# A change to a kernel

A Trainium2 kernel in Tile for eight cores. Each change is traced through the code before it is run; then its result is given, and at the end why.

## The inputs

From the reference program:

~~~python
D_MODEL = 2048
BATCH = 1
SEQ = 256
DEPTH = 2
N_A_LAYERS = DEPTH // 2
N_B_LAYERS = DEPTH - N_A_LAYERS
CONV_WIDTH = 31
CONV_DIM = D_MODEL
HEAD_DIM = 128
N_HEADS = D_MODEL // HEAD_DIM
ATTN_DIM = N_HEADS * HEAD_DIM
DILATED_GROUPS = ((128, 1), (512, 4), (2048, 16))
N_GROUPS = len(DILATED_GROUPS)
BLOCK = 128
N_BUCKETS = 32
MAX_EXACT = N_BUCKETS // 2
MAX_DISTANCE = 2048
EPS = 1e-6
kernel_name = "yoco_conformer_dilated_hybrid"
_drawn_inputs = setup_float32
def setup_float32(seed: int = 0) -> dict:
    key = jax.random.key(0)
    ks = jax.random.split(key, 16)
    f32 = jnp.float32
    D, E = D_MODEL, CONV_DIM
    nrm = lambda k, shape, scale: jax.random.normal(k, shape, f32) * scale
    return {
        "x": nrm(ks[0], (BATCH, SEQ, D), 1.0),
        "a_norm": 1.0 + nrm(ks[1], (N_A_LAYERS, D), 0.02),
        "a_w_in": nrm(ks[2], (N_A_LAYERS, D, 3 * E), D ** -0.5),
        "a_conv_w": nrm(ks[3], (N_A_LAYERS, CONV_WIDTH, E), CONV_WIDTH ** -0.5),
        "a_conv_b": nrm(ks[4], (N_A_LAYERS, E), 0.02),
        "a_ln_g": 1.0 + nrm(ks[5], (N_A_LAYERS, E), 0.02),
        "a_ln_b": nrm(ks[6], (N_A_LAYERS, E), 0.02),
        "a_w_out": nrm(ks[7], (N_A_LAYERS, E, D), E ** -0.5),
        "kv_norm": 1.0 + nrm(ks[8], (D,), 0.02),
        "w_kv": nrm(ks[9], (D, 2 * N_GROUPS * ATTN_DIM), D ** -0.5),
        "b_norm": 1.0 + nrm(ks[10], (N_B_LAYERS, D), 0.02),
        "b_w_in": nrm(ks[11], (N_B_LAYERS, D, (N_GROUPS + 1) * ATTN_DIM), D ** -0.5),
        "b_w_out": nrm(ks[12], (N_B_LAYERS, ATTN_DIM, D), ATTN_DIM ** -0.5),
        "rel_bias": nrm(ks[13], (N_BUCKETS, N_HEADS), 0.2),
        "final_norm": 1.0 + nrm(ks[14], (D,), 0.02),
    }
def setup_float32(seed=0):
    import zlib
    import numpy as np
    out = dict(_drawn_inputs(seed))
    spreads = {}
    factors = {'a_norm': 5.271,
     'a_conv_b': 3.67,
     'a_ln_g': 6.616,
     'a_ln_b': 7.917,
     'kv_norm': 8.0,
     'b_norm': 8.0,
     'rel_bias': 3.376,
     'final_norm': 2.785}
    for name, (base, spread) in spreads.items():
        noise = np.random.default_rng([zlib.crc32(name.encode()), seed]).standard_normal(out[name].shape)
        drawn = base * np.exp(spread * noise) if base else spread * noise
        out[name] = __import__('jax').numpy.asarray(drawn.astype(out[name].dtype))
    for name, factor in factors.items():
        out[name] = (out[name] * factor).astype(out[name].dtype)
    return out
def setup_inputs():
    return {k: jnp.asarray(v).astype(jnp.bfloat16) for k, v in setup_float32(0).items()}
~~~

## The kernel

This version passes the check below. Parts that the changes do not touch are left out, as marked.

~~~python
import math
import ml_dtypes
import numpy as np
from concourse import bass, mybir
BF = mybir.dt.bfloat16
HF = mybir.dt.float16
F32 = mybir.dt.float32
ACT = mybir.ActivationFunctionType
ALU = mybir.AluOpType
AX = mybir.AxisListType
ENG = mybir.EngineType
D = 2048
S = 256
KT = 16
TAPS = 31
PAD = TAPS - 1
EPS = 1e-6
HD = 128
NG = 3
NEG = -1.0e30
GROUP = [list(range(8))]
ALL = ("core_a", "core_b", "hbm")
# ... lines 23 to 35 left out
def _bucket(d):
    if d < 16:
        return d
    v = np.float32(math.log(d / 16.0) / math.log(2048 / 16) * 16)
    return min(16 + int(v), 31)
def _tables():
    onehot = np.zeros((32, 384), np.float32)
    mask = np.zeros((2, NG, 384), np.float32)
    for x in range(384):
        d = 255 - x
        if d >= 0:
            onehot[_bucket(d), x] = 1.0
        for g, (win, dil) in enumerate(((128, 1), (512, 4), (2048, 16))):
            ok = d >= 0 and d % dil == 0 and d // dil <= win // dil
            mask[:, g, x] = 0.0 if ok else NEG
    return onehot, mask
def kernel(tc, ins, outs):
# ... lines 53 to 57 left out
    with (
        tc.tile_pool(name="cst", bufs=1) as cst,
        tc.tile_pool(name="wts", bufs=8) as wts,
        tc.tile_pool(name="act", bufs=1) as sb,
        tc.tile_pool(name="tmp", bufs=2) as tmp,
        tc.tile_pool(name="drm", bufs=1, space=bass.MemoryType.DRAM) as drm,
        tc.tile_pool(name="ps", bufs=3, space=bass.MemoryType.PSUM) as ps,
        tc.tile_pool(name="psb", bufs=2, space=bass.MemoryType.PSUM) as psb,
        tc.tile_pool(name="pso", bufs=1, space=bass.MemoryType.PSUM) as pso,
    ):
        st_all = sb.tile([8, 2, 2, 256], BF, name="st_all")
        y_all = sb.tile([128, 2, 8, 2, 128], HF, name="y_all")
        ss_all = sb.tile([8, 2, 2, 128], BF, name="ss_all")
        xk_all = sb.tile([128, 2, 8, 2, 128], HF, name="xk_all")
        xb_all = sb.tile([128, 2, 8, 2, 128], HF, name="xb_all")
        o_all = y_all
        f_all = xk_all[:].rearrange("p h r c f -> p h r (c f)").bitcast(BF)
        fs_all = sb.tile([128, 2, 8, 2], F32, name="fs_all")
# ... lines 76 to 82 left out
        ):
            sems = list(cc.sems)
            def bcast(out_ap, in_ap, pattern):
                sem = sems.pop(0)
                inc = cc.remote_dma_broadcast_einops(out_ap, in_ap, remote_sem=sem, repeat=pattern)
                trig = cc.last_trigger
                cc.wait_inc(sem, inc, acquire=[out_ap])
                return trig
            def after(inst, dep):
                tc.add_manual_dep(
                    inst.ins,
                    dep.ins.name,
                    mybir.DependencyInfo(mybir.DependencyClass.Sync, mybir.DependencyReason.DATA),
                    reason="dma pacing",
                )
            g = nc.gpsimd
            rows = cst.tile([16, 128], BF, name="rows")
            rows_c = cst.tile([64, 128], BF, name="rows_c")
            pid = nc.sync.partition_id()
            x_d = ins["x"].rearrange("o (t p) d -> p (o t) d", p=128)
            xin = [tmp.tile([128, D], BF, tag="xs", bufs=3, name="xin%d" % h) for h in range(2)]
# ... lines 104 to 106 left out
            rows_p = cst.tile([16, 128], BF, name="rows_p")
            nc.vector.memset(rows_p[:], 0.0)
            def wload(name, view, parts=2, dep=None):
                t = wts.tile([128, KT, 256], BF, tag="w", name=name)
                v = view.rearrange("(k p) e -> p k e", p=128)
                n = KT // parts
                for i in range(parts):
                    di = nc.sync.dma_start(out=t[:, i * n:(i + 1) * n, :], in_=v[:, i * n:(i + 1) * n, :])
                    if dep is not None:
                        after(di, dep)
                return t
            def colsl(w, part):
                return w[:, bass.ds(pid * 256 + part * D, 256)]
            class Halves:
                def __init__(self, name, view):
                    self.t = wts.tile([128, KT, 256], BF, tag="w", name=name)
                    self.v = view.rearrange("(k p) e -> p k e", p=128)
                def __getitem__(self, i):
                    return self.t[i]
                def load(self, i, dep=None, parts=2):
                    n = KT // parts
                    di = nc.sync.dma_start(out=self.t[:, i * n:(i + 1) * n, :], in_=self.v[:, i * n:(i + 1) * n, :])
                    if dep is not None:
                        after(di, dep)
            a_w = ins["a_w_in"][0]
            w_b = Halves("w_b", colsl(a_w, 1))
            w_b.load(0, parts=4)
            nc.sync.dma_start(out=rows[0:16, :], in_=ins["a_norm"][0, :].rearrange("(k p) -> k p", p=128))
            nc.scalar.dma_start(out=rows_c[0:62, :], in_=ins["a_conv_w"][0].rearrange("i (c p) -> (i c) p", p=128))
            for i in range(1, 4):
                w_b.load(i, parts=4)
            w_a = wload("w_a", colsl(a_w, 0), 4)
            for i, nm in enumerate(("a_conv_b", "a_ln_g", "a_ln_b", "kv_norm", "b_norm")):
# ... lines 140 to 144 left out
            idb = cst.tile([128, 128], BF, name="idb")
# ... lines 146 to 149 left out
            idf = cst.tile([128, 128], F32, name="idf")
            g.tensor_copy(idf[:], idb[:])
            xr = sb.tile([128, 2, 256], BF, name="xr")
            nc.sync.dma_start(out=xr[:], in_=ins["x"][:, :, bass.ds(pid * 256, 256)].rearrange("o (t p) d -> p (o t) d", p=128))
            oh = cst.tile([32, 384], BF, name="oh")
            nc.sync.dma_start(out=oh[:], in_=oh_d[:, :])
            rb = cst.tile([32, 2], BF, name="rb")
            nc.sync.dma_start(out=rb[:], in_=ins["rel_bias"][:, :])
            mk = cst.tile([2 * NG, 384], F32, name="mk")
            nc.sync.dma_start(out=mk[:], in_=mask_d.rearrange("a b f -> (a b) f"))
            gf = cst.tile([128, 256], BF, name="gf")
            nc.sync.dma_start(out=gf[:], in_=ins["final_norm"][:].partition_broadcast(128))
            jrev = cst.tile([128, 128], BF, name="jrev")
            nc.sync.dma_start(out=jrev[:], in_=jrev_d[:, :])
            w_oa = wts.tile([128, KT, 256], BF, tag="w", name="w_oa")
            oa_v = ins["a_w_out"][0].rearrange("(k p) e -> p k e", p=128)
            nc.sync.dma_start(out=w_oa[:, 0:8, :], in_=oa_v[:, 0:8, :])
            w_kv = ins["w_kv"]
            w_v = [Halves("w_v%d" % i, colsl(w_kv, 2 * i + 1)) for i in range(NG)]
            idh = cst.tile([128, 128], HF, name="idh")
            g.tensor_copy(idh[:], idf[:])
            wz_t = cst.tile([128, 512], BF, name="wz_t")
            nc.vector.memset(wz_t[:], 0.0)
            epsb = cst.tile([128, 1], F32, name="epsb")
            nc.vector.memset(epsb[:], EPS)
            mean_c = cst.tile([128, 1], BF, name="mean_c")
            nc.vector.memset(mean_c[:], 1.0 / D)
            mean_h = cst.tile([128, 1], HF, name="mean_h")
            nc.vector.memset(mean_h[:], 1.0 / D)
            ones8 = cst.tile([8, 128], BF, name="ones8")
            nc.vector.memset(ones8[:], 1.0)
            onesb = cst.tile([128, 128], BF, name="onesb")
            nc.vector.memset(onesb[:], 1.0)
            sc_bc = sb.tile([128, 2, 256], F32, name="sc_bc")
            rbA = sb.tile([128, 2, 128], F32, name="rbA")
            sci_tok = sb.tile([128, 2], F32, name="sci_tok")
            pw = pso.tile([128, 512], F32, tag="po", name="pw")
            def warm(n, m):
                for i in range(n):
                    nc.tensor.matmul(pw[:, 0:m], wz_t[:, 0:128], wz_t[:, 0:m], start=True, stop=True)
            warm(8, 512)
            def rstd_from(out, ms, tmp_tile):
                nc.scalar.activation(tmp_tile, ms, ACT.Ln, bias=epsb[:], scale=1.0)
                nc.scalar.activation(out, tmp_tile, ACT.Exp, scale=-0.5)
            def sg1(e, in_, **kw):
                nc.scalar.activation(e, in_, ACT.Exp, scale=-1.0, **kw)
            def sg2(e):
                nc.vector.tensor_scalar(e, e, 1e18, 1.0, ALU.min, ALU.add)
            def sg3(e):
                nc.scalar.activation(e, e, ACT.Ln)
                nc.scalar.activation(e, e, ACT.Exp, scale=-1.0)
            def sigmoid(e, in_):
                sg1(e, in_)
                sg2(e)
                sg3(e)
            prm_a = cst.tile([128, 96], F32, name="prm_a")
            prm = cst.tile([128, 16], F32, name="prm")
            hT = sb.tile([128, 2, KT, 128], HF, tag="hT", name="hT")
            rss = []
            xss = []
            def x_sq(h, ssa, q, on_act, cs=None):
                cs = cs or slice(q * 512, (q + 1) * 512)
                sq = tmp.tile([128, 512], BF, tag="sqj%d" % on_act, name="sq")[:, 0:cs.stop - cs.start]
                if on_act:
                    nc.scalar.activation(sq, xin[h][:, cs], ACT.Square, scale=D ** -0.5, accum_out=ssa[:, q:q + 1])
                else:
                    nc.vector.scalar_tensor_tensor(
                        sq, xin[h][:, cs], 1.0 / D, xin[h][:, cs], ALU.mult, ALU.mult, accum_out=ssa[:, q:q + 1]
                    )
            def x_rs(h, ssa):
                ss = tmp.tile([128, 1], F32, tag="ss", name="ss")
                nc.vector.reduce_sum(ss[:], ssa[:], axis=AX.X)
                rs = tmp.tile([128, 1], F32, tag="rs", name="rs")
                rstd_from(rs[:], ss[:], ss[:])
                rss.append(rs)
                return rs
            def x_diag(rs):
                dd = tmp.tile([128, 2, 128], BF, tag="dd", name="dd")
                nc.vector.tensor_scalar(dd[:, 0, :], idf[:], rs[:], None, ALU.mult)
                nc.vector.scalar_tensor_tensor(dd[:, 1, :], idf[:], rs[:], dd[:, 0, :], ALU.mult, ALU.subtract)
                return dd
            def x_scale(h):
                rs = rss[h]
                sc = tmp.tile([128, 2], F32, tag="sc", name="sc")
                nc.vector.tensor_scalar(sc[:, 0:1], rs[:], 1.0, None, ALU.min)
                nc.vector.reciprocal(sc[:, 1:2], sc[:, 0:1])
                nc.vector.tensor_copy(sci_tok[:, h:h + 1], sc[:, 1:2])
            def x_xs(h, qs, on_act=()):
                xs, rs = xss[h], rss[h]
                for q in qs:
                    cs = slice(q * 512, (q + 1) * 512)
                    if q in on_act:
                        nc.scalar.mul(xs[:, cs], xin[h][:, cs], rs[:])
                    else:
                        nc.vector.tensor_scalar(xs[:, cs], xin[h][:, cs], rs[:], None, ALU.mult)
            def x_tr(h, qs, on_act=(), big=(), late=False):
                for q in qs:
                    if q in big:
                        pt = psb.tile([128, 4, 4, 128], HF, tag="big", name="pt")[:, 0]
                    else:
                        pt = ps.tile([128, 4, 128], HF, tag="pj", name="pt")
                    for j in range(4):
                        k = q * 4 + j
                        nc.tensor.transpose(pt[:, j, :], xss[h][:, k * 128:(k + 1) * 128], idh[:])
                    def ev(q=q, pt=pt):
                        if q in on_act:
                            for j in range(4):
                                k = q * 4 + j
                                nc.scalar.mul(hT[:, h, k, :], pt[:, j, :], prm_a[:, k:k + 1])
                        else:
                            nc.vector.tensor_tensor(
                                hT[:, h, q * 4:q * 4 + 4, :],
                                pt[:, 0:4, :],
                                prm_a[:, q * 4:q * 4 + 4].unsqueeze(2).to_broadcast([128, 4, 128]),
                                ALU.mult,
                            )
                    if late:
                        return ev
                    ev()
            dg = cst.tile([128, 2, TAPS, 128], BF, name="dg")
            pa = ps.tile([128, 512], BF, tag="pj", name="pa")
# ... lines 271 to 273 left out
            ssa0 = tmp.tile([128, 5], F32, tag="ssa0", bufs=1, name="ssa0")
# ... lines 275 to 282 left out
            xss.append(tmp.tile([128, D], HF, tag="xs", bufs=3, name="xs0"))
            x_xs(0, (0, 2, 1, 3), (2,))
            NGT = (TAPS - 1) // 2
            gs = cst.tile([128, NGT, 2], F32, name="gs")
# ... lines 287 to 292 left out
            dgs = cst.tile([128, 2, NGT, 128], HF, name="dgs")
            ssa1 = tmp.tile([128, 4], F32, tag="ssa", name="ssa")
            def pool_diag(out, src, n):
                g.affine_select(
                    out=out,
                    in_=src.unsqueeze(2).to_broadcast([128, n, 128]),
                    compare_op=ALU.is_equal,
                    fill=0.0,
                    base=0,
                    pattern=[[0, n], [-1, 128]],
                    channel_multiplier=1,
                )
            def dve_diag(k, n):
                nc.vector.tensor_tensor(
                    dgs[:, 0, k:k + n, :],
                    idb[:].unsqueeze(1).to_broadcast([128, n, 128]),
                    gs[:, k:k + n, 0:1].to_broadcast([128, n, 128]),
                    ALU.mult,
                )
# ... lines 312 to 315 left out
            def tr0(pool, tag, ks, n, groups):
                pt = pool.tile([128, n, 128], HF, tag=tag, name="pt")
# ... lines 318 to 339 left out
            u = sb.tile([128, 2, PAD + S], HF, name="u")
            nc.vector.memset(u[:, :, 0:PAD], 0.0)
            us = sb.tile([128, 2, (PAD + S) // 2], HF, name="us")
            nc.vector.memset(us[:, :, 0:PAD // 2], 0.0)
            dve_diag(3, 4)
            def newA():
                return ps.tile([128, 2, 128], F32, tag="pj", name="pA")
            def projA(p, w, h, ks=range(KT)):
                ks = list(ks)
                for k in ks:
                    for ct in range(2):
                        nc.tensor.matmul(
                            p[:, ct, :],
                            w[:, k, ct * 128:(ct + 1) * 128],
                            hT[:, h, k, :],
                            start=(k == 0 and ct == 0),
                            stop=(k == KT - 1 and ct == 1),
                        )
            def newE():
                return tmp.tile([128, 2, 128], F32, tag="eb", bufs=3, name="e")
            def u_mul(h, p, sg):
                for ct in range(2):
                    nc.vector.tensor_tensor(
                        u[:, ct, PAD + h * 128:PAD + (h + 1) * 128], p[ct][:, ct, :], sg[:, ct, :], ALU.mult
                    )
            c_sb = sb.tile([128, 2, 2, 128], HF, name="c_sb")
            csq = sb.tile([128, 2, 2, 128], BF, name="csq")
            trig = {}
            marks = {}
            cb = lambda ct: prm[:, 0 + ct:1 + ct]
            lg = lambda ct: prm[:, 2 + ct:3 + ct]
            lb = lambda ct: prm[:, 4 + ct:5 + ct]
            gk = lambda ct: prm[:, 6 + ct:7 + ct]
            gb = lambda ct: prm[:, 8 + ct:9 + ct]
            nlb = lambda ct: prm[:, 10 + ct:11 + ct]
            def params():
                pr = ps.tile([128, 512], BF, tag="pj", name="pr")
                nc.tensor.transpose(pr[:, 0:16], rows_p[:], idb[0:16, 0:16])
                nc.vector.tensor_copy(prm[:], pr[:, 0:16])
                nc.vector.tensor_scalar(prm[:, 10:12], prm[:, 4:6], -1.0, None, ALU.mult)
            def us_add(h):
                lo = (PAD + h * 128) // 2
                v = u[:].rearrange("p c (m t) -> p c m t", t=2)
                nc.vector.tensor_tensor(
                    us[:, :, lo:lo + 64], v[:, :, lo:lo + 64, 0], v[:, :, lo:lo + 64, 1], ALU.add
                )
            def conv(h, ct):
                p = ps.tile([128, 512], F32, tag="pj", name="pc")
                for i in range(TAPS):
                    nc.tensor.matmul(
                        p[:, 0:128],
                        dg[:, ct, i, :],
                        u[:, ct, h * 128 + i:h * 128 + i + 128],
                        start=(i == 0),
                        stop=(i == TAPS - 1),
                    )
                nc.vector.tensor_scalar(c_sb[:, h, ct, :], p[:, 0:128], cb(ct), None, ALU.add)
                nc.scalar.activation(csq[:, h, ct, :], p[:, 0:128], ACT.Square, bias=cb(ct))
            def conv2(h, ct, pool=ps, tag="pj"):
                p = ps.tile([128, 512], F32, tag="pj", name="pc")
                pC = pool.tile([128, 512], F32, tag=tag, name="pcs")
                v = u[:].rearrange("p c (m t) -> p c m t", t=2)
                b = h * 64
                for i in range(0, TAPS, 2):
                    nc.tensor.matmul(
                        p[:, 0:64],
                        dg[:, ct, i, :],
                        v[:, ct, b + i // 2:b + i // 2 + 64, 0],
                        start=(i == 0),
                        stop=(i == TAPS - 1),
                    )
                for i in range(1, TAPS, 2):
                    nc.tensor.matmul(
                        p[:, 64:129],
                        dg[:, ct, i, :],
                        v[:, ct, b + i // 2:b + i // 2 + 65, 1],
                        start=(i == 1),
                        stop=(i == TAPS - 2),
                    )
                for k in range(NGT + 1):
                    nc.tensor.matmul(
                        pC[:, 0:64],
                        dg[:, ct, 0, :] if k == 0 else dgs[:, ct, k - 1, :],
                        us[:, ct, b + k:b + k + 64],
                        start=(k == 0),
                        stop=(k == NGT),
                    )
                c2 = c_sb[:, h, ct, :].rearrange("p (m t) -> p m t", t=2)
                t = tmp.tile([128, 2, 65], F32, tag="ctmp", name="ctmp")
                nc.vector.tensor_copy(t[:, 1, :], p[:, 64:129])
                nc.vector.tensor_tensor(t[:, 0, 0:64], p[:, 0:64], t[:, 1, 1:65], ALU.add)
                nc.vector.scalar_tensor_tensor(c2[:, :, 0], p[:, 0:64], cb(ct), t[:, 1, 0:64], ALU.add, ALU.add)
                nc.vector.scalar_tensor_tensor(c2[:, :, 1], pC[:, 0:64], cb(ct), t[:, 0, 0:64], ALU.add, ALU.subtract)
                nc.scalar.activation(csq[:, h, ct, :], c_sb[:, h, ct, :], ACT.Square)
            def stats(h, mid=None):
                p = psb.tile([128, 1024], F32, tag="big", name="pst")
                for ct in range(2):
                    nc.tensor.matmul(p[0:1, 0:128], mean_h[:], c_sb[:, h, ct, :], start=(ct == 0), stop=(ct == 1))
                if mid is not None:
                    mid()
                for ct in range(2):
                    nc.tensor.matmul(p[0:1, 128:256], mean_c[:], csq[:, h, ct, :], start=(ct == 0), stop=(ct == 1))
                return p
            def hl(p, n, mark):
                st = tmp.tile([1, 2, n], BF, tag="st%d" % n, name="st")
                marks[mark] = nc.scalar.copy(st[:, 0, :], p[0:1, 0:n])
                nc.vector.tensor_tensor(st[:, 1, :], p[0:1, 0:n], st[:, 0, :], ALU.subtract)
                return st
            def stats_send(h, p):
                st = hl(p, 256, "e1%d" % h)
                trig["e1%d" % h] = bcast(
                    st_all[:, h].rearrange("p a f -> p (a f)"), st[:].rearrange("p a f -> p (a f)"), "R p f -> S (R p) f"
                )
            def ln_mm(h):
                p = pso.tile([128, 2, 128], F32, tag="po", name="pl")
                for i in range(2):
                    nc.tensor.matmul(
                        p[:].rearrange("p a b -> p (a b)"), ones8[:], st_all[:, h, i, :], start=(i == 0), stop=(i == 1)
                    )
                return p
            def ln_rs(h, p, mid=None):
                d = tmp.tile([128, 2, 128], F32, tag="d", name="d")
                va = tmp.tile([128, 128], F32, tag="va", name="va")
                nc.scalar.activation(va[:], p[:, 0, :], ACT.Square)
                nc.vector.tensor_tensor(va[:], p[:, 1, :], va[:], ALU.subtract)
                nc.vector.tensor_scalar(va[:], va[:], 0.0, None, ALU.max)
                if mid is not None:
                    mid()
                rstd_from(va[:], va[:], va[:])
                nc.vector.tensor_tensor(
                    d[:], c_sb[:, h, :, :], p[:, 0:1, :].to_broadcast([128, 2, 128]), ALU.subtract
                )
                return d, va
            def ln_x(h, d, va, e, mid=None):
                for ct in range(2):
                    nc.vector.scalar_tensor_tensor(d[:, ct, :], d[:, ct, :], lg(ct), va[:], ALU.mult, ALU.mult)
                    sg1(e[:, ct, :], d[:, ct, :], bias=nlb(ct))
                    if ct == 0 and mid is not None:
                        mid()
            def ez_den(e):
                nc.vector.tensor_scalar(e, e, 4.0e9, 1.0, ALU.min, ALU.add)
            def ln_y(h, d, e, ez, pz, mid=None):
                q = tmp.tile([128, 2, 128], F32, tag="q", name="q")
                y = tmp.tile([128, 2, 128], HF, tag="y", name="y")
                for ct in range(2):
                    ez_den(e[:, ct, :])
                    nc.vector.tensor_tensor(e[:, ct, :], e[:, ct, :], ez[:, ct, :], ALU.mult)
                    sg3(e[:, ct, :])
                for ct in range(2):
                    nc.vector.scalar_tensor_tensor(q[:, ct, :], d[:, ct, :], lb(ct), pz[:, ct, :], ALU.add, ALU.mult)
                if mid is not None:
                    mid()
                for ct in range(2):
                    yi = nc.vector.tensor_tensor(y[:, ct, :], q[:, ct, :], e[:, ct, :], ALU.mult)
                    marks.setdefault("e2%d" % h, yi)
                    trig["e2%d" % h] = bcast(y_all[:, h, :, ct, :], y[:, ct, :], "R p f -> S p R f")
            x1T = sb.tile([128, 2, S], F32, name="x1T")
            xres = sb.tile([128, 2, S], F32, name="xres")
            bsrc = sb.tile([128, 2, 2, 128], HF, name="bsrc")
            def prep_s(h, dd):
                p = psb.tile([128, 1024], F32, tag="big", name="psc")
                for i in range(2):
                    nc.tensor.matmul(p[:, 0:128], onesb[:], dd[:, i, :], start=(i == 0), stop=(i == 1))
                nc.scalar.copy(rbA[:, h, :], p[:, 0:128])
            def prep_c(h):
                x_scale(h)
                nc.vector.tensor_scalar(sc_bc[:, h, 0:128], rbA[:, h, :], 1.0, None, ALU.min)
                nc.vector.reciprocal(sc_bc[:, h, 128:256], sc_bc[:, h, 0:128])
            def prep_x():
                pt = psb.tile([128, 2, 2, 128], BF, tag="big", name="px")
                for h in range(2):
                    for ct in range(2):
                        nc.tensor.transpose(pt[:, ct, h, :], xr[:, h, ct * 128:(ct + 1) * 128], idb[:])
                nc.vector.tensor_copy(xres[:].rearrange("p c (h f) -> p c h f", h=2), pt[:])
            KORD = list(range(0, KT, 2)) + list(range(1, KT, 2))
            def outA(h, ct):
                p = ps.tile([128, 512], F32, tag="pj", name="pO")
                for k in KORD:
                    nc.tensor.matmul(
                        p[:, 0:128],
                        w_oa[:, k, ct * 128:(ct + 1) * 128],
                        y_all[:, h, k // 2, k % 2, :],
                        start=(k == KORD[0]),
                        stop=(k == KORD[-1]),
                    )
                return p
            def outA_ev(h, ct, p, sq):
                hs = slice(h * 128, (h + 1) * 128)
                ksrc = tmp.tile([128, 128], HF, tag="ksrc", name="ksrc")
                nc.vector.tensor_tensor(x1T[:, ct, hs], p[:, 0:128], xres[:, ct, hs], ALU.add)
                nc.vector.scalar_tensor_tensor(
                    ksrc[:], x1T[:, ct, hs], gk(ct), sc_bc[:, h, 0:128], ALU.mult, ALU.mult
                )
                trig["e3%d" % h] = bcast(xk_all[:, h, :, ct, :], ksrc[:], "R p f -> S p R f")
                nc.scalar.activation(sq[:, ct, :], x1T[:, ct, hs], ACT.Square)
                nc.vector.scalar_tensor_tensor(
                    bsrc[:, h, ct, :], x1T[:, ct, hs], gb(ct), sc_bc[:, h, 0:128], ALU.mult, ALU.mult
                )
            def e3b(h):
                trig["e3b%d" % h] = bcast(xb_all[:, h], bsrc[:, h], "R p c f -> S p R c f")
            def ssx(h, sq):
                p = psb.tile([128, 1024], F32, tag="big", name="pss")
                for ct in range(2):
                    nc.tensor.matmul(p[0:1, 0:128], mean_c[:], sq[:, ct, :], start=(ct == 0), stop=(ct == 1))
                st = hl(p, 128, "e3s%d" % h)
                trig["e3s%d" % h] = bcast(
                    ss_all[:, h].rearrange("p a f -> p (a f)"), st[:].rearrange("p a f -> p (a f)"), "R p f -> S (R p) f"
                )
            rbc = sb.tile([128, S], F32, name="rbc")
            rtok = sb.tile([128, 2], F32, name="rtok")
            def rstdB(h):
                p = pso.tile([128, 512], F32, tag="po", name="pr")
                for i in range(2):
                    nc.tensor.matmul(p[:, 0:128], ones8[:], ss_all[:, h, i, :], start=(i == 0), stop=False)
                for i in range(2):
                    nc.tensor.matmul(p[:, 128:129], ss_all[:, h, i, :], ones8[:, 0:1], start=False, stop=(i == 1))
                l1 = tmp.tile([128, 129], F32, tag="l1", name="l1")
                rstd_from(l1[:], p[:, 0:129], l1[:])
                nc.vector.tensor_tensor(rtok[:, h:h + 1], l1[:, 128:129], sci_tok[:, h:h + 1], ALU.mult)
                nc.vector.tensor_tensor(rbc[:, h * 128:(h + 1) * 128], l1[:, 0:128], sc_bc[:, h, 128:256], ALU.mult)
            v_sb = sb.tile([128, 2, NG, 256], BF, name="v_sb")
            def mmV(gi, h):
                p = ps.tile([128, 512], F32, tag="pj", name="pV")
                for k in KORD:
                    nc.tensor.matmul(
                        p[:, 0:256], xk_all[:, h, k // 2, k % 2, :], w_v[gi][:, k, :], start=(k == KORD[0]), stop=(k == KORD[-1])
                    )
                return p
            def evV(gi, h, p):
                nc.scalar.mul(v_sb[:, h, gi, :], p[:, 0:256], rtok[:, h:h + 1])
            def projT(w, src, hd):
                p = ps.tile([128, 512], F32, tag="pj", name="pT")
                for k in KORD:
                    nc.tensor.matmul(
                        p[:, 0:256],
                        w[:, k, hd * 128:(hd + 1) * 128],
                        src[:, :, k // 2, k % 2, :],
                        start=(k == KORD[0]),
                        stop=(k == KORD[-1]),
                    )
                return p
            brev = []
            def bias_rb():
                rb3 = cst.tile([32, 2, NG], BF, name="rb3")
                nc.vector.tensor_copy(rb3[:], rb[:].unsqueeze(2).to_broadcast([32, 2, NG]))
                return rb3
            def bias_mm(rb3):
                pb = psb.tile([128, 1024], F32, tag="big", name="pb")
                nc.tensor.matmul(pb[0:2 * NG, 0:384], rb3[:].rearrange("p a b -> p (a b)"), oh[:], start=True, stop=True)
                return pb
            def bias_row(pb):
                brow = cst.tile([2 * NG, 384], BF, name="brow")
                nc.vector.tensor_tensor(brow[:], mk[:], pb[0:2 * NG, 0:384], ALU.add)
                bd = drm.tile([2 * NG, 384], BF, name="bd")
                nc.sync.dma_start(out=bd[:], in_=brow[:])
                return bd
            def bias_load(bd, dep):
                bt = cst.tile([128, 2, NG, 256], BF, name="brev")
                src = bass.AP(bd[:].tensor, bd[:].offset, [[1, 128], [384, 6], [1, 256]])
                after(g.dma_start(out=bt[:].rearrange("p a b f -> p (a b) f"), in_=src), dep)
                brev.append(bt)
            def mmK(hd, h, p=None, ks=None):
                p = p or ps.tile([128, 512], F32, tag="pj", name="pK")
                for k in ks or KORD:
                    nc.tensor.matmul(
                        p[:, 0:128],
                        w_k[0][:, k, hd * 128:(hd + 1) * 128],
                        xk_all[:, h, k // 2, k % 2, :],
                        start=(k == KORD[0]),
                        stop=(k == KORD[-1]),
                    )
                return p
            def evK(hd, h, p):
                hs = slice(h * 128, (h + 1) * 128)
                nc.vector.tensor_tensor(kT[:, hd, 0, hs], p[:, 0:128], rbc[:, hs], ALU.mult)
            b_w = ins["b_w_in"][0]
            w_k = [None] * NG
            p_b0 = newA()
            projA(p_b0, w_b, 0, (0, 1, 2, 3, 4, 5, 6, 7, 12, 13, 14, 8, 9, 10, 11, 15))
            e_b0 = newE()
            sigmoid(e_b0[:], p_b0[:])
            dve_diag(7, 8)
            p_a0 = [newA() for ct in range(2)]
            for ks, cts in ((range(0, 12), None), (range(12, KT), (0,)), (range(12, KT), (1,))):
                for k in ks:
                    for ct in cts or (0, 1):
                        nc.tensor.matmul(
                            p_a0[ct][:, ct, :],
                            w_a[:, k, ct * 128:(ct + 1) * 128],
                            hT[:, 0, k, :],
                            start=(k == 0),
                            stop=(k == KT - 1),
                        )
            prep_s(0, dd0)
            u_mul(0, p_a0, e_b0)
            params()
            us_add(0)
            for q in range(4):
                x_sq(1, ssa1, q, 1 - q % 2)
            rs1 = x_rs(1, ssa1)
            conv2(0, 0)
            xss.append(tmp.tile([128, D], HF, tag="xs", bufs=3, name="xs1"))
            x_xs(1, (0, 1, 2, 3), (2,))
            conv(0, 1)
            rb3 = bias_rb()
            x_tr(1, (0,))
            ev1 = x_tr(1, (1,), (), (1,), late=True)
            p_z = newA()
            stats_send(0, stats(0, lambda: projA(p_z, w_z, 0, range(0, 2))))
            ev1()
            x_tr(1, (2,))
            w_v[0].load(0, marks["e10"])
            after(nc.sync.dma_start(out=w_oa[:, 8:16, :], in_=oa_v[:, 8:16, :]), marks["e10"])
            for w, i in ((w_v[0], 1), (w_v[1], 0), (w_v[1], 1)):
                w.load(i, marks["e10"])
            projA(p_z, w_z, 0, range(2, KT))
            e_z = newE()
            sg1(e_z[:], p_z[:])
            prep_c(0)
            pl = ln_mm(0)
            x_tr(1, (3,), (3,))
            p_b1 = newA()
            projA(p_b1, w_b, 1)
            d, va = ln_rs(0, pl)
            ez_den(e_z[:])
            e_b1 = newE()
            sg1(e_b1[:], p_b1[:])
            e_y = newE()
            ln_x(0, d, va, e_y)
            sg2(e_b1[:])
            sg3(e_b1[:])
            p_a1 = newA()
            projA(p_a1, w_a, 1)
            pb = bias_mm(rb3)
            ln_y(0, d, e_y, e_z, p_z, mid=lambda: (u_mul(1, (p_a1, p_a1), e_b1), us_add(1)))
            w_v[2].load(0, marks["e20"])
            w_v[2].load(1, marks["e20"])
            w_k[0] = Halves("w_k0", colsl(w_kv, 0))
            w_k[0].load(0, marks["e20"])
            prep_x()
            bd = bias_row(pb)
            conv2(1, 0)
            conv2(1, 1, pso, "po")
            dd1 = x_diag(rs1)
            sq0 = tmp.tile([128, 2, 128], BF, tag="sqx", name="sqx")
            p0 = outA(0, 0)
            ps1 = stats(1)
            p1 = outA(0, 1)
            stats_send(1, ps1)
            prep_s(1, dd1)
            outA_ev(0, 0, p0, sq0)
            outA_ev(0, 1, p1, sq0)
            e3b(0)
            p_z = newA()
            projA(p_z, w_z, 1, range(0, 8))
            ssx(0, sq0)
            pl = ln_mm(1)
            d, va = ln_rs(1, pl)
            w_k[0].load(1, marks["e3s0"])
            w_k[1] = Halves("w_k1", colsl(w_kv, 2))
            projA(p_z, w_z, 1, range(8, 16))
            e_y = newE()
            e_z = newE()
            sg1(e_z[:], p_z[:])
            ln_x(1, d, va, e_y)
            ez_den(e_z[:])
            ln_y(1, d, e_y, e_z, p_z)
            w_k[1].load(0, marks["e21"])
            w_k[1].load(1, marks["e21"])
            kqT = sb.tile([128, 2, 2, NG, S], HF, tag="hT", name="kqT")
            kT = kqT[:, 0]
            qT = kqT[:, 1]
            pv0 = mmV(0, 0)
            rstdB(0)
            prep_c(1)
            evV(0, 0, pv0)
            evV(1, 0, mmV(1, 0))
            p0 = mmK(0, 0)
            evK(0, 0, p0)
            p1 = mmK(1, 0, ks=KORD[0:6])
            sq1 = tmp.tile([128, 2, 128], BF, tag="sqx", name="sqx")
            outA_ev(1, 0, outA(1, 0), sq1)
            outA_ev(1, 1, outA(1, 1), sq1)
            pv2 = mmV(2, 0)
            e3b(1)
            ssx(1, sq1)
            evV(2, 0, pv2)
            mmK(1, 0, p1, KORD[6:16])
            evK(1, 0, p1)
            dep = trig["e31"]
            w_k[2] = wload("w_k2", colsl(w_kv, 4), dep=dep)
            w_q = [wload("w_q%d" % gi, colsl(b_w, gi), dep=dep) for gi in range(NG)]
            w_zb = wload("w_zb", colsl(b_w, NG), dep=dep)
            w_ob = wload("w_ob", ins["b_w_out"][0], dep=dep)
            bias_load(bd, dep)
            szB = sb.tile([128, 2, S], F32, name="szB")
            y2 = sb.tile([128, 2, 2, 128], HF, name="y2")
            def projK(gi, hd):
                p = projT(w_k[gi], xk_all, hd)
                nc.vector.tensor_tensor(kT[:, hd, gi, :], p[:, 0:256], rbc[:], ALU.mult)
            def proj_half(w, hd, t):
                p = ps.tile([128, 512], F32, tag="pj", name="pH")
                for k in KORD:
                    nc.tensor.matmul(
                        p[:, 0:128],
                        w[:, k, hd * 128:(hd + 1) * 128],
                        xb_all[:, t, k // 2, k % 2, :],
                        start=(k == KORD[0]),
                        stop=(k == KORD[-1]),
                    )
                return p
            def projQ(gi, hd, t):
                ts = slice(t * 128, (t + 1) * 128)
                p = proj_half(w_q[gi], hd, t)
                nc.vector.scalar_tensor_tensor(qT[:, hd, gi, ts], p[:, 0:128], HD ** -0.5, rbc[:, ts], ALU.mult, ALU.mult)
            def projZ(hd, t):
                return proj_half(w_zb, hd, t)
            def z1(t, p):
                zz = tmp.tile([128, 128], F32, tag="zz", name="zz")
                nc.vector.tensor_tensor(zz[:], p[:, 0:128], rbc[:, t * 128:(t + 1) * 128], ALU.mult)
                e = tmp.tile([128, 128], F32, tag="ez", name="ez")
                sg1(e[:], zz[:])
                return zz, e
            def z2(hd, t, zz, e):
                nc.vector.tensor_tensor(szB[:, hd, t * 128:(t + 1) * 128], zz[:], e[:], ALU.mult)
            def att_s(hd, t):
                n = 128 * (t + 1)
                s = psb.tile([128, 1024], F32, tag="big", name="s")
                ts = slice(t * 128, (t + 1) * 128)
                banks = [[0, 1], [2]] if t == 1 else [[0, 1, 2]]
                for gs in banks:
                    lo, hi = gs[0], gs[-1] + 1
                    nc.tensor.matmul(s[:, lo * n:hi * n], jrev[:], brev[0][:, hd, lo:hi, 256 - n:256], start=True, stop=False)
                    for gi in gs:
                        nc.tensor.matmul(
                            s[:, gi * n:(gi + 1) * n], qT[:, hd, gi, ts], kT[:, hd, gi, 0:n], start=False, stop=(gi == gs[-1])
                        )
                nm = tmp.tile([128, 1], F32, tag="nm", name="nm")
                nc.vector.reduce_max(nm[:], s[:, 0:NG * n], axis=AX.X, negate=True)
                return t, s, nm
            def att_e(t, s, nm):
                n = 128 * (t + 1) * NG
                pe = tmp.tile([128, 768], BF, tag="pe", name="pe")
                den = tmp.tile([128, 1], F32, tag="den", name="den")
                nc.scalar.activation(pe[:, 0:n], s[:, 0:n], ACT.Exp, bias=nm[:], accum_out=den[:])
                return pe, den
            def att_d(pe, den):
                rd = tmp.tile([128, 1], F32, tag="rd", name="rd")
                nc.vector.reciprocal(rd[:], den[:])
                dr = tmp.tile([128, 128], BF, tag="dr", name="dr")
                nc.vector.tensor_scalar(dr[:], idb[:], rd[:], None, ALU.mult)
                return pe, dr
            def att_tb(pe, dr, blocks, dst):
                for i, b in enumerate(blocks):
                    nc.tensor.matmul(
                        dst[:, i * 128:(i + 1) * 128], pe[:, b * 128:(b + 1) * 128], dr[:], start=True, stop=True
                    )
            def pts_tile(i):
                return tmp.tile([128, 384], BF, tag="pts%d" % i, name="pts")
            def att_o(hd, t, pts, po):
                nb = t + 1
                for b in range(NG * nb):
                    gi, kb = b // nb, b % nb
                    nc.tensor.matmul(
                        po[:, hd * 128:(hd + 1) * 128],
                        v_sb[:, kb, gi, hd * 128:(hd + 1) * 128],
                        pts[b // 3][:, (b % 3) * 128:(b % 3 + 1) * 128],
                        start=(b == 0),
                        stop=(b == NG * nb - 1),
                    )
            def att_y(hd, t, po):
                ts = slice(t * 128, (t + 1) * 128)
                nc.vector.tensor_tensor(y2[:, t, hd, :], po[:, hd * 128:(hd + 1) * 128], szB[:, hd, ts], ALU.mult)
            def send_y(hd, t):
                bcast(o_all[:, t, :, hd, :], y2[:, t, hd, :], "R p f -> S p R f")
            xhl = sb.tile([128, 2, 2, S], BF, name="xhl")
            g.tensor_copy(xhl[:, 0], x1T[:])
            g.tensor_tensor(xhl[:, 1], x1T[:], xhl[:, 0], ALU.subtract)
            def x1tok(h):
                for ct in range(2):
                    for i in range(2):
                        nc.tensor.matmul(
                            pf[h][ct][:, 0:128],
                            xhl[:, i, ct, h * 128:(h + 1) * 128],
                            idb[:],
                            start=(i == 0),
                            stop=False,
                        )
            p = mmV(0, 1)
            rstdB(1)
            evV(0, 1, p)
            for gi in (1, 2):
                evV(gi, 1, mmV(gi, 1))
            for hd in range(2):
# ... lines 834 to 836 left out
            def outB(h, hd):
                for ct in range(2):
                    for r in range(8):
                        nc.tensor.matmul(
                            pf[h][ct][:, 0:128],
                            o_all[:, h, r, hd, :],
                            w_ob[:, 2 * r + hd, ct * 128:(ct + 1) * 128],
                            start=False,
                            stop=(hd == 1 and r == 7),
                        )
            x2g = [[sb.tile([128, 128], BF, name="x2g%d%d" % (h, ct)) for ct in range(2)] for h in range(2)]
            fs = [sb.tile([128, 2], F32, name="fs%d" % h) for h in range(2)]
            def big():
                return psb.tile([128, 2, 512], F32, tag="big", name="ptp")
# ... lines 851 to 861 left out
            a10 = att_d(*a10)
            sg2(z00[1][:])
            z10 = z1(0, projZ(1, 0))
            sg3(z00[1][:])
            sg2(z10[1][:])
            projQ(0, 0, 1)
            pt0 = big()
# ... lines 869 to 873 left out
            nc.scalar.copy(t10[:], pt0[:, 1, 0:384])
            sg3(z10[1][:])
            z2(0, 0, *z00)
            projQ(1, 0, 1)
            projQ(2, 0, 1)
            z2(1, 0, *z10)
            po = pso.tile([128, 512], F32, tag="po", name="po0")
# ... lines 881 to 899 left out
            po = pso.tile([128, 512], F32, tag="po", name="po1")
            att_o(0, 1, t01, po)
            a11 = att_d(*a11)
            sg2(z01[1][:])
            sg3(z01[1][:])
            z11 = z1(1, projZ(1, 1))
            pf = [[ps.tile([128, 512], F32, tag="pj", name="pF%d" % i) for i in range(2)]]
            pf.append([ps.tile([128, 512], F32, tag="pj", name="pF2")])
# ... lines 908 to 914 left out
            nc.scalar.copy(t11[1][:], pt3[:, 0, 0:384])
            sg2(z11[1][:])
            sg3(z11[1][:])
            z2(0, 1, *z01)
            att_y(0, 1, po)
# ... lines 920 to 922 left out
            po1 = psb.tile([128, 1024], F32, tag="big", name="po1b")
# ... lines 924 to 927 left out
            pf[1].append(pso.tile([128, 512], F32, tag="po", name="pF3"))
# ... lines 929 to 932 left out
            jk = tmp.tile([128, 256], BF, tag="jk", name="jk")
            def fin_x(h, ct):
                cs = slice(ct * 128, (ct + 1) * 128)
                nc.vector.tensor_tensor(x2g[h][ct][:], pf[h][ct][:, 0:128], gf[:, cs], ALU.mult)
                bcast(f_hv[:, h, :, ct, :], x2g[h][ct][:], "R p f -> S p R f")
            def fin_sq(h, ct):
                cs = slice(ct * 128, (ct + 1) * 128)
                nc.scalar.activation(
                    jk[:, cs], pf[h][ct][:, 0:128], ACT.Square, scale=D ** -0.5, accum_out=fs[h][:, ct:ct + 1]
                )
            def fin_fs(h):
                bcast(fs_all[:, h], fs[h][:], "R p f -> S p R f")
            def fin_sum(h):
                sf = tmp.tile([128, 1], F32, tag="sf", name="sf")
                nc.vector.reduce_sum(sf[:], fs_all[:, h].rearrange("p r c -> p (r c)"), axis=AX.X)
                return sf
            def fin_rs(sf):
                rstd_from(sf[:], sf[:], sf[:])
            def fin_out(h, ot, sf, lo, hi):
                nc.vector.tensor_scalar(ot[:, lo:hi], f_all[:, h, lo:hi], sf[:], None, ALU.mult)
                nc.sync.dma_start(
                    out=o_d[:, h, lo * 256:hi * 256], in_=ot[:, lo:hi].rearrange("p r f -> p (r f)")
                )
            o_d = outs[0].rearrange("o (t p) d -> p (o t) d", p=128)
            ots = [tmp.tile([128, 8, 256], BF, tag="xs", bufs=3, name="ot") for h in range(2)]
# ... lines 958 to 976 left out
~~~

## The check

Each version is built for the chip and then run in the instruction-level simulator with its race detector on. The run must end, and the outputs must be finite and agree with the reference within bounds. A version can fail by a data race, a semaphore race, a deadlock, NaN or inf, wrong values, a read of memory that it has not written, or a refusal by the build. The simulator fills memory that was never written with NaN and refuses most reads of bytes that still belong to an earlier tile. Tile gives a tile its slot at its first write; tiles of one tag take their slots in the order in which the code first writes them, while other ready work may be reordered; a deadlock over slots is found when the kernel is built.

## Change 1, to the kernel above

~~~diff
--- before.py
+++ after.py
@@ -504,7 +504,8 @@
             def prep_c(h):
                 x_scale(h)
                 nc.vector.tensor_scalar(sc_bc[:, h, 0:128], rbA[:, h, :], 1.0, None, ALU.min)
-                nc.vector.reciprocal(sc_bc[:, h, 128:256], sc_bc[:, h, 0:128])
+                nc.scalar.activation(sc_bc[:, h, 128:256], sc_bc[:, h, 0:128], ACT.Ln)
+                nc.scalar.activation(sc_bc[:, h, 128:256], sc_bc[:, h, 128:256], ACT.Exp, scale=-1.0)
             def prep_x():
                 pt = psb.tile([128, 2, 2, 128], BF, tag="big", name="px")
                 for h in range(2):
@@ -641,6 +642,7 @@
             xss.append(tmp.tile([128, D], HF, tag="xs", bufs=3, name="xs1"))
             x_xs(1, (0, 1, 2, 3), (2,))
             conv(0, 1)
+            prep_c(0)
             rb3 = bias_rb()
             x_tr(1, (0,))
             ev1 = x_tr(1, (1,), (), (1,), late=True)
@@ -650,32 +652,35 @@
             x_tr(1, (2,))
             w_v[0].load(0, marks["e10"])
             after(nc.sync.dma_start(out=w_oa[:, 8:16, :], in_=oa_v[:, 8:16, :]), marks["e10"])
-            for w, i in ((w_v[0], 1), (w_v[1], 0), (w_v[1], 1)):
-                w.load(i, marks["e10"])
+            w_v[0].load(1, marks["e10"])
+            w_v[1].load(0, marks["e10"])
             projA(p_z, w_z, 0, range(2, KT))
             e_z = newE()
             sg1(e_z[:], p_z[:])
-            prep_c(0)
+            ev3 = x_tr(1, (3,), late=True)
             pl = ln_mm(0)
-            x_tr(1, (3,), (3,))
             p_b1 = newA()
             projA(p_b1, w_b, 1)
             d, va = ln_rs(0, pl)
+            ev3()
             ez_den(e_z[:])
             e_b1 = newE()
-            sg1(e_b1[:], p_b1[:])
             e_y = newE()
             ln_x(0, d, va, e_y)
-            sg2(e_b1[:])
-            sg3(e_b1[:])
+            sg1(e_b1[:], p_b1[:])
             p_a1 = newA()
             projA(p_a1, w_a, 1)
             pb = bias_mm(rb3)
-            ln_y(0, d, e_y, e_z, p_z, mid=lambda: (u_mul(1, (p_a1, p_a1), e_b1), us_add(1)))
-            w_v[2].load(0, marks["e20"])
-            w_v[2].load(1, marks["e20"])
+            def b1_sig():
+                sg2(e_b1[:])
+                sg3(e_b1[:])
+            ln_y(0, d, e_y, e_z, p_z, mid=b1_sig)
+            u_mul(1, (p_a1, p_a1), e_b1)
+            us_add(1)
+            w_v[1].load(1, marks["e20"])
             w_k[0] = Halves("w_k0", colsl(w_kv, 0))
             w_k[0].load(0, marks["e20"])
+            w_k[0].load(1, marks["e20"])
             prep_x()
             bd = bias_row(pb)
             conv2(1, 0)
@@ -695,7 +700,7 @@
             ssx(0, sq0)
             pl = ln_mm(1)
             d, va = ln_rs(1, pl)
-            w_k[0].load(1, marks["e3s0"])
+            w_v[2].load(0, marks["e3s0"])
             w_k[1] = Halves("w_k1", colsl(w_kv, 2))
             projA(p_z, w_z, 1, range(8, 16))
             e_y = newE()
@@ -704,6 +709,7 @@
             ln_x(1, d, va, e_y)
             ez_den(e_z[:])
             ln_y(1, d, e_y, e_z, p_z)
+            w_v[2].load(1, marks["e21"])
             w_k[1].load(0, marks["e21"])
             w_k[1].load(1, marks["e21"])
             kqT = sb.tile([128, 2, 2, NG, S], HF, tag="hT", name="kqT")
~~~

### Trace

Step 1. The diff, hunk by hunk.
- `prep_c`: the vector reciprocal into `sc_bc[:, h, 128:256]` becomes two scalar-engine activations, Ln then Exp with scale -1.
- `prep_c(0)` moves from after `sg1(e_z...)` to just after `conv(0, 1)`.
- Weight loads (tag "w", 8 slots): `w_v[1]` half 1 moves behind mark e20. `w_k[0]` half 1 moves from e3s0 to e20. `w_v[2]` half 0 moves to e3s0 and half 1 to e21.
- `x_tr(1, (3,), (3,))` becomes `ev3 = x_tr(1, (3,), late=True)`, with `ev3()` after `ln_rs(0, pl)`. This touches tag "pj" (3 PSUM slots) and `hT[:, 1, 12:16, :]`.
- `sg1(e_b1...)` moves behind `ln_x`. `sg2`/`sg3` on `e_b1` become the `mid` of `ln_y(0)`. `u_mul(1)` and `us_add(1)` move behind `ln_y(0)`. This touches tag "eb" (3 slots), `u` and `us`.

Step 2. Is the new `prep_c` legal, and are its inputs written? `sc_bc[:, h, 0:128]` is min(`rbA`, 1), an F32 SBUF tile. `rbA` is a broadcast of rstd, which is positive, so Ln is finite and Exp(-ln v) gives 1/v. The second activation works in place on the range the first wrote, and Tile adds that dependency. For h=0, `rbA[:, 0]` is written by `nc.scalar.copy(rbA[:, h, :], p[:, 0:128])` in `prep_s(0, dd0)`, which is called before `u_mul(0...)` and therefore before the new `prep_c(0)`. `x_scale(0)` reads `rss[0]`; `rs1 = x_rs(1, ssa1)` has appended the second entry and the first belongs to half 0 (its exact call is in left-out lines). `prep_c(1)` has `prep_s(1, dd1)` in front of it. The new form is sound, with the engine's usual small table error.

Step 3. Tag "w": does the reordering starve a slot or expose an unloaded half? First writes now run w_b, w_a, w_z (its load is left out), w_oa, w_v0, w_v1, w_k0, w_v2: eight tiles. Formerly the last two were w_v2, w_k0. The ninth, w_k1, first written under e21, needs a released slot. w_b's last reader is `projA(p_b1, w_b, 1)`, much earlier. The named marks exist when used: e10 comes from `stats_send(0...)`, e20 from `ln_y(0)`, e3s0 from `ssx(0, sq0)`, e21 from `ln_y(1)`. All readers follow their loads: `mmV(0, 0)`, `mmV(1, 0)`, `mmK(0, 0)` and `mmV(2, 0)` stand after `w_v[2].load(1, marks["e21"])`. e20 needs w_z, w_b, w_a, the conv statistics and the exchange, none of which waits on a load behind e20. No cycle appears here.

Step 4. Tag "eb": `newE()` is called for e_b1 and then e_y, but e_y is now written first, by `sg1(e[:, ct, :], d[:, ct, :]...)` in `ln_x`. Slots follow first writes: e_z, e_y, e_b1. e_b0 was last read in `u_mul(0, p_a0, e_b0)`, so three live tiles fit three slots. Half 1's e_z and e_y come after `u_mul(1...)` has read e_b1. This closes.

Step 5. `e_b1` and `u`: `sg1` (after `ln_x`), `sg2` and `sg3` (in `mid`), then `u_mul(1, (p_a1, p_a1), e_b1)` keep their order. `us_add(1)` follows `u_mul` and precedes `conv2(1, 0)`. `mid` sits after the `q` loop and touches neither q nor y. The chain is intact.

Step 6. PSUM tag "pj", three slots: p_z stays live until `ln_y(0)`. The q=2 pt is evacuated at once, pt for q=3 is live until `ev3()`, and then come p_b1 and p_a1. Naming the slots A, B and C: p_z takes A, pt2 takes B, pt3 takes C, p_b1 takes B after pt2's evacuation, and p_a1 takes C after `ev3()`. `ev3()` needs the transposes, `prm_a` and vector work before it, and `ln_rs` needs `pl`, which comes before p_b1 on TensorE. `conv2(1, 0)` takes two tiles after p_b1 and p_z are finished. No slot deadlock.

Step 7. Who writes `hT[:, 1, 12:16, :]` before it is read? In `x_tr` with qs=(3,), the transposes j=0..3 give k=12..15 and write only `pt`. The copy into hT is inside `def ev`, and with `if late: return ev` it is not issued. The new sequence is:

`ev3 = x_tr(1, (3,), late=True)`
`pl = ln_mm(0)`
`p_b1 = newA()`
`projA(p_b1, w_b, 1)`
`d, va = ln_rs(0, pl)`
`ev3()`

`projA` is called with the default `ks=range(KT)`. First trip k=0 reads `hT[:, 1, 0, :]`, written by `x_tr(1, (0,))`. Middle trip k=7 was written by `ev1()`. k=11 was written by `x_tr(1, (2,))`. k=12 reads `hT[:, 1, 12, :]`, whose only printed writer is `ev3()`, two lines further down. The last trip, k=15, is in the same state. That is 4 k values times 2 ct, or 8 matmuls.

Step 8. Could anything else have filled these bytes, or could the scheduler delay the matmuls? `tr0` is partly left out; its visible role is half 0, and the old `x_tr(1, (3,), (3,))` was the printed producer for this range. `hT` is the first tile of tag "hT" in a bufs=1 pool; `kqT` reuses the slot much later. Tile derives dependencies from traced order: matmuls traced first and a write traced afterwards give a write-after-read edge, so the write waits for the matmuls. No schedule can put the evacuation first. The late `ev1` does not share this fault: between its creation and `ev1()` stand only `projA(p_z, w_z, 0, range(0, 2))`, the statistics and their send, which read no hT half 1.

Step 9. Consequence: the moving operand at k=12..15 is memory never written, filled with NaN. Were the read let through, all 128 partitions and both ct columns of p_b1 would be wrong, then e_b1, u half 1 and everything after. `projA(p_a1, w_a, 1)` follows `ev3()` and would be right, but cannot rescue e_b1.

Step 10. Weighing. The stale read in step 7 is certain on every schedule and precedes any output. Slots, marks, weight halves and the new reciprocal all close. Since the hT slot already belongs to this tile, there is no missing slot for the build to complain of. The first failure forecast is the read of never-written hT bytes by `projA(p_b1, w_b, 1)`.

Verdict before the run: it reads memory that it has not written, or goes out of bounds (chance of passing: 3 in 100).

### Result

The version read memory that it had not written, or went out of bounds.

~~~text
concourse.bass_interp.WorkerFailure: Worker process crashed during simulation: 1 (exit code 1), 2 (exit code 1), 3 (exit code 1), 4 (exit code 1), 5 (exit code 1), 6 (exit code 1), 7 (exit code 1), 8 (exit code 1)
Worker 1 raised RuntimeError: Attempt to read data for sbuf tensor hT_212 (id: 44) accessed memory that's uninitialized
(The other workers' errors are in this exception's `raised`, and on stderr.)
~~~

## Trying a fix

Step 7 found this fault: `hT_212` in the message is the tile `hT`, whose k=12..15 for half 1 `projA(p_b1, w_b, 1)` reads before `ev3()` writes them. The repair puts `ev3()` before that call; the late-evacuation form itself can stay.

~~~diff
--- before.py
+++ after.py
@@ -660,8 +660,8 @@
             ev3 = x_tr(1, (3,), late=True)
             pl = ln_mm(0)
+            ev3()
             p_b1 = newA()
             projA(p_b1, w_b, 1)
             d, va = ln_rs(0, pl)
-            ev3()
             ez_den(e_z[:])
             e_b1 = newE()
~~~

With `ev3()` traced first, all sixteen k slices of half 1 have a writer before `projA` reads them. The evacuation needs the transposes, `prm_a` and the vector work before it, and it releases a "pj" slot earlier, so three slots still hold p_z, p_b1 and p_a1. The "w" and "eb" orders are untouched. What remains is a fault hidden behind the read, in left-out lines or in the table error of the new Ln and Exp reciprocal; both seem unlikely. Chance of passing: 91 in 100.

The patched version passed the check.

The run confirms that the first fault is gone and shows no second one in the simulator; the patched version was not run on a chip. The patch cures the fault. It gives up one part of the change, the evacuation deferred past `projA(p_b1, w_b, 1)` and `ln_rs(0, pl)`. `ev3()` directly before `pl = ln_mm(0)` would serve as well. The other hunks passed together, and none was tested alone.

## Why change 1 failed

A read needs a write issued before it, because dependencies follow the order in which the code issues instructions. The rule comes from the code and the message. Before the change, `x_tr(1, (3,), (3,))` issued its evacuation at once, ahead of `projA`. A chip would be harmed too, by the code's own order: it would multiply leftover SBUF bytes. Not run.

The trace in hindsight. Step 7 decided it, by setting the unissued write against the default `ks=range(KT)`. Step 8 holds as well: the write-after-read edge leaves the scheduler no way out. Step 2 rested on left-out lines for the first entry of `rss`, step 3 for the load of `w_z`, and step 8 partly for `tr0`. Step 9 reaches too far with "everything after": half 0 reads no `u` of half 1, as `conv2(0, 0)` and `conv(0, 1)` stop before it, so work on half 0 alone, such as `outA(0, 0)`, stays clean although it comes later in the code. Step 10 calls the read stale, but these bytes of `hT` had never been written, as step 9 says.

To carry over. When a change turns an evacuation into a deferred call, list every read issued between the creation of that call and its invocation, and compare the index ranges they read, default arguments included, with the range it writes.
